# A change to a kernel

A Trainium2 kernel in raw Bass. Each change is traced through the code before it is run; then its result is given, and at the end why.

## The inputs

From the reference program:

~~~python
D_MODEL = 1024
BATCH = 1
SEQ = 1024
DEPTH = 1
D_MIX = D_MODEL
D_CONV = D_MIX // 2
CONV_GROUPS = 8
CONV_WIDTH = 31
D_HGRN = D_MIX - D_CONV
HGRN_HEADS = 4
HGRN_HEAD_DIM = D_HGRN // HGRN_HEADS
HGRN_CHUNK = 64
D_IN = 2 * D_CONV + 4 * D_HGRN
PEER_HEADS = 8
PEER_KEY_DIM = 256
PEER_N_KEYS = 128
PEER_N_EXPERTS = PEER_N_KEYS * PEER_N_KEYS
PEER_TOPK = 16
PEER_BLOCK = 128
EPS = 1e-6
kernel_name = "hybrid_conv_hgrn2_peer_block"
_drawn_inputs = setup_inputs
def setup_inputs(seed: int = 0) -> dict:
    key = jax.random.key(seed)
    ks = jax.random.split(key, 16)
    f32 = jnp.float32
    nrm = lambda k, shp, sc: jax.random.normal(k, shp, f32) * sc
    return {
        "x": jax.random.normal(ks[0], (BATCH, SEQ, D_MODEL), f32),
        "norm_mix_g": 1.0 + nrm(ks[1], (DEPTH, D_MODEL), 0.02),
        "w_in": nrm(ks[2], (DEPTH, D_MODEL, D_IN), D_MODEL ** -0.5),
        "conv_w": nrm(ks[3], (DEPTH, CONV_WIDTH, D_CONV), CONV_WIDTH ** -0.5),
        "conv_b": nrm(ks[4], (DEPTH, D_CONV), 0.02),
        "conv_norm_g": 1.0 + nrm(ks[5], (DEPTH, D_CONV), 0.02),
        "conv_norm_b": nrm(ks[6], (DEPTH, D_CONV), 0.02),
        "hgrn_lb_logits": nrm(ks[7], (DEPTH + 1, D_HGRN), 0.1),
        "hgrn_norm_g": 1.0 + nrm(ks[8], (DEPTH, D_HGRN), 0.02),
        "w_out": nrm(ks[9], (DEPTH, D_MIX, D_MODEL), D_MIX ** -0.5),
        "norm_ffn_g": 1.0 + nrm(ks[10], (DEPTH, D_MODEL), 0.02),
        "peer_w_query": nrm(ks[11], (DEPTH, D_MODEL, PEER_HEADS * PEER_KEY_DIM), D_MODEL ** -0.5),
        "peer_sub_keys": nrm(ks[12], (DEPTH, PEER_HEADS, 2, PEER_N_KEYS, PEER_KEY_DIM // 2),
                             (PEER_KEY_DIM // 2) ** -0.5),
        "peer_u": nrm(ks[13], (DEPTH, PEER_N_EXPERTS, D_MODEL), D_MODEL ** -0.5),
        "peer_v": nrm(ks[14], (DEPTH, PEER_N_EXPERTS, D_MODEL), 0.5),
        "final_norm_g": 1.0 + nrm(ks[15], (D_MODEL,), 0.02),
    }
def setup_inputs(seed=0):
    import zlib
    import numpy as np
    out = dict(_drawn_inputs(seed))
    spreads = {}
    factors = {}
    for name, (base, spread) in spreads.items():
        noise = np.random.default_rng([zlib.crc32(name.encode()), seed]).standard_normal(out[name].shape)
        drawn = base * np.exp(spread * noise) if base else spread * noise
        out[name] = __import__('jax').numpy.asarray(drawn.astype(out[name].dtype))
    for name, factor in factors.items():
        out[name] = (out[name] * factor).astype(out[name].dtype)
    return out
~~~

## The kernel

This version passes the check below. Parts that the changes do not touch are left out, as marked.

~~~python
from contextlib import ExitStack
import concourse.bass as bass
from concourse import mybir
from concourse.bass import IndirectOffsetOnAxis, ds
P = 128
T = 1024
D = 1024
TB = T // P
KC = D // P
HALF = 512
NH = T // HALF
CG = 4
# ... lines 13 to 30 left out
NSTAT = 16
# ... lines 32 to 87 left out
class NormSplit:
    def __init__(self, done, turn, src, scaled, small, psum, banks, ident, gain, xh, xl):
        self.first = TB * turn
        self.src, self.scaled, self.psum, self.banks = src, scaled, psum, banks
        self.ident, self.gain, self.xh, self.xl = ident, gain, xh, xl
        self.ss, self.ms, self.rms, self.rstd = (small[:, TB * i:TB * (i + 1)] for i in range(4))
# ... lines 94 to 96 left out
    def signals(sems):
        return [sems(f"norm_{n}") for n in ("sq", "ms", "rms", "rstd", "scaled", "tp", "hi", "lo")]
# ... lines 99 to 107 left out
    def root(self, act, t):
        act.wait_ge(self.ms_done, self.first + t + 1)
        act.activation(self.rms[:, t:t + 1], self.ms[:, t:t + 1], ACT.Sqrt).then_inc(self.rms_done, 1)
# ... lines 111 to 120 left out
    def scale(self, dve, t):
        dve.wait_ge(self.rms_done, self.first + t + 1)
        dve.reciprocal(self.rstd[:, t:t + 1], self.rms[:, t:t + 1]).then_inc(self.rstd_done, 1)
        dve.wait_ge(self.rstd_done, self.first + t + 1)
        dve.scalar_tensor_tensor(out=self.scaled[:, t % 3, :], in0=self.src[:, t, :], scalar=self.rstd[:, t:t + 1],
# ... lines 126 to 187 left out
def hybrid_block(nc, x, const_f, const_b, const_m, const_e, params, mix_g, ffn_g, w_stream, w_v, w_out, w_q,
                 keys, u_t, u_rows, v_t, final_g, out, gates, acts, normed):
    top = ExitStack()
    with top:
# ... lines 192 to 195 left out
        psum = top.enter_context(nc.psum_tensor("psum", [P, 8, HALF], F32))
        cf = sb(top, "cf", [P, 3 * P + TOPK], F32)
        ident, group_mean, stat = cf[:, 0:P], cf[:, P:2 * P], cf[:, 2 * P:3 * P]
# ... lines 199 to 223 left out
        with ExitStack() as outer:
            region_k = sb(outer, "region_k", [P, 8, T], F32)
            region_w = sb(outer, "region_w", [P, 8, T], F32)
            with ExitStack() as ctx:
                shared = mixer(nc, ctx, sb, sems, psum, region_x, region_y, region_k, region_w, ident, group_mean,
                               stat, const_b, const_m, param, lbs, ring_in, w_stream, w_v, w_out, acts)
                project_out(nc, ctx, sb, sems, norms, psum, region_x, region_y, region_k, region_w, shared, param, const_e,
                            acts, ident, stat, x, x_in, gain_in, const_in, ffn_g, small, normed, ring_q, w_q)
# ... lines 232 to 275 left out
def mixer(nc, ctx, sb, sems, psum, region_x, y, region_k, region_w, ident, group_mean, stat, const_b, const_m,
# ... lines 277 to 318 left out
    with nc.Block() as blk:
        @blk.sync
        def _(sp):
# ... lines 322 to 335 left out
            def put(j):
                sp.wait_ge(wo_lo, j + 1)
                sp.dma_start(stash[j, :, 0:HALF], wo_h[:, j % 2, :].bitcast(F32)).then_inc(wo_out[j % 2], 16)
                sp.dma_start(stash[KC + j, :, 0:HALF], wo_l[:, j % 2, :].bitcast(F32)).then_inc(wo_out[j % 2], 16)
# ... lines 340 to 353 left out
        def _(pe):
            begin(pe, proj)
            def turns(first, end, before_v, skip=0):
                with pe.Fori(first, end) as turn:
                    for s in range(2):
                        pe.wait_ge(w_lo, BASE + item(turn, s, before_v) + 1)
                        for h in range(NH):
                            b = 2 * s + h
                            cols = slice(h * HALF, (h + 1) * HALF)
# ... lines 363 to 383 left out
        def _(act):
# ... lines 385 to 387 left out
            def slices(turn, first, body, ahead, before_v, skip=0):
                for s in range(2):
                    for h in range(NH):
# ... lines 391 to 396 left out
            def forget(ps, c, h):
                act.activation(logf[:, ds(c, 1), h * HALF:(h + 1) * HALF], ps, ACT.Sigmoid, scale=BACK)
                return act.activation(key[:, ds(c, 1), h * HALF:(h + 1) * HALF], ps, ACT.Sigmoid, scale=-BACK)
            def gate(ps, c, h):
                return act.activation(glu[:, ds(c, 1), PAD + h * HALF:PAD + (h + 1) * HALF], ps, ACT.Sigmoid,
                                      scale=BACK)
            def silu_to(buf):
                return lambda ps, c, h: act.activation(buf[:, ds(c, 1), h * HALF:(h + 1) * HALF], ps, ACT.Silu,
# ... lines 405 to 466 left out
        def _(dve):
# ... lines 468 to 481 left out
            def gated(pair, s):
                turn = AS[pair]
                for h in range(NH):
# ... lines 485 to 487 left out
                    a = glu[:, 2 * pair + s, PAD + h * HALF:PAD + (h + 1) * HALF]
# ... lines 489 to 493 left out
            def taps(pair, start, end):
                first = pair * 2 * TAPS
                with dve.Fori(start, end) as tap:
# ... lines 497 to 547 left out
    def gate_half(n):
        c, h = divmod(n, NH)
        return G[0] + c // 2, c % 2, c, slice(h * HALF, (h + 1) * HALF)
    def unit(buf, n):
        c, h = divmod(n, NH)
        return buf[:, c, h * HALF:(h + 1) * HALF]
# ... lines 554 to 564 left out
    with nc.Block() as blk:
# ... lines 566 to 626 left out
        def _(act):
# ... lines 628 to 663 left out
            for n in range(TB):
# ... lines 665 to 668 left out
                if n in (NH, 2 * NH):
                    ring.high(act, n // NH - 1, first_g + 1)
# ... lines 671 to 673 left out
        def _(pool):
            begin(pool, [k_mul])
            ring.low(pool, 0, item(G[0], 0, False))
            for n in range(TB):
# ... lines 678 to 693 left out
                if n in (NH, 2 * NH):
                    s = n // NH - 1
# ... lines 696 to 698 left out
        def _(pe):
            begin(pe, [sc_mm, kt_mm, u_mm, o_mm])
            pe.wait_ge(init, BASE + 1)
            def gate_part(n, first, end):
# ... lines 703 to 707 left out
                for k in range(first, end):
# ... lines 709 to 713 left out
                if end == KC:
# ... lines 715 to 731 left out
                    last.then_inc(sc_mm, 1)
                    if l < G_FIRST:
                        gate_part(n, l, l + 1)
                pe.wait_ge(k_mul, BASE + n * (LV + 2) + (LV + 2))
                pe.wait_ge(kt_ok, BASE + n)
                for hh in range(CG):
                    last = pe.transpose(bank(2)[:, hh, :], k_end[:, hh, :], ident)
                last.then_inc(kt_mm, 1)
                pe.wait_ge(kt_ok, BASE + n + 1)
                pe.wait_ge(s_ok, BASE + 2 * n)
                for c in range(2):
                    r = slice(c * CHUNK, (c + 1) * CHUNK)
                    for hh in range(CG):
                        last = pe.matmul(bank(3 + c)[:, hh, :], k_end_t[r, hh, :], v_blk[r, hh, :],
                                         start=True, stop=True)
                    last.then_inc(u_mm, 1)
                pe.wait_ge(sc_ok, BASE + n * (LV + 1) + (LV + 1))
                pe.matmul(psum[:, C_BANK, :], group_mean, unit(y, n), start=True, stop=True).then_inc(c_mm, 1)
                pe.wait_ge(o_ok, BASE + n)
                for hh in range(CG):
                    pe.matmul(bank(5)[:, hh, :], v_blk[:, hh, :], att[:, hh, :], start=(hh == 0), stop=False,
                              skip_group_check=True)
                pe.wait_ge(q_mul, BASE + n * (LV + 1) + (LV + 1))
                for c in range(2):
                    if c == 1:
                        gate_part(n, G_FIRST, KC)
                    pe.wait_ge(s_ok, BASE + 2 * n + c)
                    for hh in range(CG):
                        last = pe.matmul(bank(5)[:, hh, c * CHUNK:(c + 1) * CHUNK], state[c][:, hh, :],
                                         q_beg[:, hh, c * CHUNK:(c + 1) * CHUNK], start=False,
                                         stop=(c == 1), skip_group_check=True)
                    last.then_inc(o_mm, 1)
    return glu, gte, hg_flat, spare, hgrn_gain, wo_in
def project_out(nc, ctx, sb, sems, norms, psum, region_x, y, region_k, region_w, shared, param, const_e, stash, ident, stat,
                x, x_in, gain_in, const_in, ffn_g, small, normed, ring, w_q):
    glu, gte, hg_flat, spare, hgrn_gain, wo_in = shared
    h_acc = region_x
    xh, xl = halves(y)
    yh, yl = halves(region_k)
    oh, ol = halves(region_w)
    sq_hgrn, sq_conv = region_k[:, 0:CG, :], region_k[:, CG:2 * CG, :]
    scaled = hg_flat[:, :].rearrange("p (s n) -> p s n", s=3)
    gain = spare[:, :]
    spread = glu[0:NSTAT, 0, 0:2 * CG * P].rearrange("p (c n) -> p c n", n=P)
    rstd = glu[0:NSTAT, 1, 0:T]
    (stat_mm, root_ok, rstd_ok, spread_mm, scaled_ok, gated_ok, gate_ok, silu_ok, hi_ok, low_dve, low_pool, o_mm,
     h_ok, normed_out) = (sems(f"po_{n}") for n in (
         "stat_mm", "root", "rstd", "spread_mm", "scaled", "gated", "gate", "silu", "hi", "low_dve", "low_pool",
         "mm", "h_ok", "normed_out"))
    n = NormSplit(norms, 1, h_acc, scaled, small, psum, (0, 1, 2, 3), ident, gain, xh, xl)
    ORDER = [*range(CG, 2 * CG), *range(CG)]
    UNITS = [(c, h) for h in range(NH) for c in ORDER]
    PER_HALF = len(ORDER)
    def at(buf, unit):
        c, h = unit
        return buf[:, c, h * HALF:(h + 1) * HALF]
    def squares(c, h):
        if c >= CG:
            return at(sq_hgrn, (c - CG, h))
        u = NH * c + h
        return sq_conv[:, :, u * P:(u + 1) * P]
    def place(i):
        return sum(c >= CG for c, _ in UNITS[:i]), sum(c < CG for c, _ in UNITS[:i])
    with nc.Block() as blk:
        @blk.sync
        def _(sp):
            sp.dma_start(glu[0:NSTAT, 0, 0:2 * CG * P], const_e).then_inc(const_in, 16)
            for half in range(2):
                k = slice(half * KC // 2, (half + 1) * KC // 2)
                for i, (part, first) in enumerate(((oh, 0), (ol, KC))):
                    sp.dma_start(part[:, k, :].bitcast(F32), stash[first + k.start:first + k.stop, :, 0:HALF].rearrange(
                        "j p n -> p j n")).then_inc(wo_in[i], 16)
            for i in range(TB // 2):
                load_pair(sp, h_acc, x, x_in, i)
                if i == 0:
                    sp.dma_start(gain, ffn_g).then_inc(gain_in, 16)
            ring.first_load(sp, w_q)
            for t in range(GATHERED):
                sp.wait_ge(n.scaled_done, n.first + t + 1)
                sp.dma_start(normed[t, :, :], scaled[:, t, :]).then_inc(normed_out, 16)
# ... lines 812 to 820 stand in the diff
                for i in range(start, end):
                    c, h = UNITS[i]
                    pe.wait_ge(rstd_ok, h + 1)
                    if i >= 4:
# ... lines 825 to 833 stand in the diff
                half = t // (TB // NH)
                rows = slice(t * P, (t + 1) * P)
                pe.wait_ge(low_dve, (half + 1) * CG)
                pe.wait_ge(low_pool, (half + 1) * CG)
                for h in range(2):
# ... lines 839 to 844 stand in the diff
                        pe.matmul(a, yh[:, k, rows], oh[:, k, cols], start=(k == 0), stop=False)
                        pe.matmul(a, yh[:, k, rows], ol[:, k, cols], start=False, stop=False)
                        last = pe.matmul(a, yl[:, k, rows], oh[:, k, cols], start=False, stop=(k == KC - 1))
                    last.then_inc(o_mm, 1)
                    if t == 0:
                        spreads(PER_HALF + 4 * h, PER_HALF + 4 * h + 4)
                if t == 1:
                    pe.wait_ge(scaled_ok, len(UNITS))
                if t >= 1:
                    n.transpose(pe, t - 1)
            n.transpose(pe, TB - 1)
        @blk.scalar
        def _(act):
            g, b = param("conv_g"), param("conv_nb")
            def high(i):
                c, h = UNITS[i]
                hgrn, conv_units = place(i)
                if c >= CG:
                    act.wait_ge(gated_ok, hgrn + 1)
                else:
                    act.wait_ge(silu_ok, conv_units + 1)
                act.activation(at(yh, (c, h)), at(y, (c, h)), ACT.Copy,
                               scale=1.0 if c >= CG else XS).then_inc(hi_ok, 1)
            def shape(i):
                c, h = UNITS[i]
                if c < CG:
                    act.wait_ge(scaled_ok, i + 1)
                    act.activation(at(y, (c, h)), at(y, (c, h)), ACT.Silu, scale=g[:, c:c + 1],
# ... lines 873 to 881 stand in the diff
                for i in range(first, first + PER_HALF):
                    shape(i)
                    if i > first:
                        high(i - 1)
                high(first + PER_HALF - 1)
            ring.first_high(act)
            for t in range(TB):
                act.wait_ge(h_ok, 2 * t + 2)
                if t == 3:
                    act.wait_ge(normed_out, 16 * GATHERED)
                n.square(act, t)
                n.root(act, t)
                if t == 1:
                    act.wait_ge(low_dve, NH * CG)
                    act.wait_ge(low_pool, NH * CG)
                if t >= 1:
                    n.high(act, t - 1)
            n.high(act, TB - 1)
        @blk.vector
        def _(dve):
            def gate(i):
                c, h = UNITS[i]
                if c >= CG:
                    dve.wait_ge(scaled_ok, i + 1)
                    dve.wait_ge(gate_ok, h * CG + c - CG + 1)
                    dve.scalar_tensor_tensor(out=at(y, (c, h)), in0=at(y, (c, h)),
                                             scalar=hgrn_gain[:, c - CG:c - CG + 1], in1=at(gte, (c - CG, h)),
                                             op0=ALU.mult, op1=ALU.mult).then_inc(gated_ok, 1)
            def low(i):
                if UNITS[i][0] < CG:
                    dve.wait_ge(hi_ok, i + 1)
                    dve.scalar_tensor_tensor(out=at(yl, UNITS[i]), in0=at(y, UNITS[i]), scalar=XS,
                                             in1=at(yh, UNITS[i]), op0=ALU.mult, op1=ALU.subtract).then_inc(
                                                 low_dve, 1)
            for h in range(NH):
                dve.wait_ge(root_ok, h + 1)
                a = rstd[:, h * HALF:(h + 1) * HALF]
                dve.reciprocal(a, a).then_inc(rstd_ok, 1)
                first, end = h * PER_HALF, (h + 1) * PER_HALF
                for i in range(first, end):
                    dve.wait_ge(spread_mm, i + 1)
                    dve.tensor_tensor(at(y, UNITS[i]), at(y, UNITS[i]), psum[:, i % 4, :],
                                      ALU.mult).then_inc(scaled_ok, 1)
                    if i > first:
                        gate(i - 1)
                    if i >= first + 3:
                        low(i - 3)
                for i in range(end - 3, end):
                    low(i)
            for t in range(TB):
                dve.wait_ge(x_in[t // 2], 32)
                for h in range(2):
                    i = 2 * t + h
                    dve.wait_ge(o_mm, i + 1)
                    a = h_acc[:, t, h * HALF:(h + 1) * HALF]
                    dve.scalar_tensor_tensor(out=a, in0=psum[:, 4 + i % 4, :], scalar=BACK, in1=a, op0=ALU.mult,
                                             op1=ALU.add).then_inc(h_ok, 1)
                n.mean(dve, t)
                if t == 0:
                    dve.wait_ge(gain_in, 32)
                n.scale(dve, t)
                if t >= 1:
                    n.low(dve, t - 1)
            n.low(dve, TB - 1)
        @blk.gpsimd
        def _(pool):
            for i, unit in enumerate(UNITS):
                if unit[0] >= CG:
                    pool.wait_ge(hi_ok, i + 1)
                    pool.tensor_tensor(at(yl, unit), at(y, unit), at(yh, unit), ALU.subtract).then_inc(low_pool, 1)
            ring.first_low(pool)
def queries(nc, ctx, sb, sems, psum, xh, xl, ring, w_q, next_ring, u_t, keys, scores):
    wh, wl, w_lo = ring.wh, ring.wl, ring.w_lo
    qt = sb(ctx, "qt", [P, 2, T], F32)
    kt = sb(ctx, "kt", [P, HP, NK], F32)
    k_in = sems("keys_in")
    q_mm, q_ok, s_mm, s_ok = (sems(f"qu_{n}") for n in ("q_mm", "q_ok", "s_mm", "s_ok"))
    PAIRS = HP // 2
    with nc.Block() as blk:
        @blk.sync
        def _(sp):
            sp.dma_start(kt[:, :, :], keys).then_inc(k_in, 16)
            with sp.Fori(1, PAIRS) as pair:
# ... lines 965 to 970 left out
        def _(pe):
            begin(pe, [q_mm, s_mm], FOUR)
            with pe.Fori(0, PAIRS) as pair:
                for s in range(2):
                    pe.wait_ge(w_lo, FOUR + 2 * pair + s + 1)
                    for h in range(NH):
                        b = 2 * s + h
                        cols = slice(h * HALF, (h + 1) * HALF)
# ... lines 979 to 986 left out
                for s in range(2):
                    for h in range(NH):
# ... lines 989 to 992 left out
                        for j in range(4):
                            last = pe.matmul(psum[:, 4 + b, j * P:(j + 1) * P],
                                             qt[:, s, h * HALF + j * P:h * HALF + (j + 1) * P],
# ... lines 996 to 999 left out
        def _(act):
            begin(act, [q_ok], FOUR)
            def body(pair, next_high):
                for s in range(2):
                    for h in range(NH):
# ... lines 1005 to 1007 left out
                        act.activation(qt[:, s, h * HALF:(h + 1) * HALF], psum[:, b, :], ACT.Copy,
# ... lines 1009 to 1020 left out
        def _(dve):
            begin(dve, [s_ok], FOUR)
            with dve.Fori(0, PAIRS) as pair:
                for s in range(2):
                    for h in range(NH):
# ... lines 1026 to 1033 left out
def select_and_activate(nc, ctx, sb, sems, psum, scores, ident, iota16, const_b, xh, xl, ring, u_t, gates, acts, rows,
# ... lines 1035 to 1108 left out
    def slots(eng, pick, spread, between=None, unroll=None, few=None, last=None):
        for j in range(PICK):
            pick(j, j % 2, 0, j)
        for start, end, body in (((1, TB, pick),) if few is None else (
                (1, FEW_TURNS, few), (FEW_TURNS, ALL_TURNS, pick))):
            with eng.Fori(start, end) as n:
# ... lines 1115 to 1145 left out
    with nc.Block() as blk:
# ... lines 1147 to 1318 left out
        def _(dve):
# ... lines 1320 to 1340 left out
            def search(n, groups):
# ... lines 1342 to 1370 left out
                for first, end, width, at in ((0, WIDE, TOPK, 0), (WIDE, TOPK, NARROW, WIDE * TOPK)):
                    shape = [P, HEADS, end - first, width]
                    last = dve.tensor_tensor(
                        cand[:, :, at:at + (end - first) * width].rearrange("p h (a b) -> p h a b", b=width),
                        a[:, :, first:end, :].to_broadcast(shape), two[:, :, 1:2, 0:width].to_broadcast(shape), ALU.add)
# ... lines 1376 to 1470 left out
def combine(nc, ctx, sb, sems, psum, h_acc, region_y, buffers, u_rows, v_t, normed, rows, row_gate, dot,
# ... lines 1472 to 1490 left out
    CHUNKS_U, CHUNKS_V = ((0, 3), (3, 6), (6, 8), (8, 10)), ((0, 3), (3, 6), (6, 9), (9, 11))
# ... lines 1492 to 1510 left out
    ss, rms, rstd = (small[:, TB * i:TB * (i + 1)] for i in range(3))
# ... lines 1512 to 1539 left out
    with nc.Block() as blk:
# ... lines 1541 to 1561 left out
        def _(pe):
            def body(g, par, half, of_u):
                pe.wait_ge(v_lo, CPG * g + CPG)
                pe.wait_ge(w_lo, CPG * g + CPG)
                for o in range(O):
                    rows, cols = slice((o // 2) * P, (o // 2 + 1) * P), slice((o % 2) * HALF, (o % 2 + 1) * HALF)
# ... lines 1568 to 1578 left out
        def _(act):
# ... lines 1580 to 1593 left out
            for i, t in enumerate(TILES):
# ... lines 1595 to 1601 left out
                act.activation(rms[:, t:t + 1], ss[:, t:t + 1], ACT.Sqrt, scale=1.0 / D,
                               bias=EPS).then_inc(rms_ok, 1)
        @blk.gpsimd
        def _(pool):
            def body(g, par, half, of_u):
# ... lines 1607 to 1632 left out
                def gather(i):
                    start, end = (CHUNKS_U if of_u else CHUNKS_V)[i]
                    if not is_first(g):
                        ahead = min(end, N_U) if at_switch(g) else end
                        after(pool, row_used, used(g - 1, of_u or at_switch(g)) + ahead)
                        pool.tensor_tensor(spare[:, 2 + i:3 + i], zero[:, :], zero[:, :], ALU.add)
                    for j in range(start, end):
# ... lines 1640 to 1669 left out
        def _(dve):
# ... lines 1671 to 1695 left out
            def finish(i):
                t = TILES[i]
                dve.wait_ge(rms_ok, i + 1)
                dve.reciprocal(rstd[:, t:t + 1], rms[:, t:t + 1]).then_inc(rs_ok, 1)
                dve.wait_ge(rs_ok, i + 1)
                dve.scalar_tensor_tensor(out=h_acc[:, t, :], in0=total(t), scalar=rstd[:, t:t + 1],
# ... lines 1702 to 1749 left out
def _layout(i):
# ... lines 1751 to 1755 left out
    belongs = np.zeros((NSTAT, 2 * CG, P), f)
# ... lines 1757 to 1760 left out
    size = np.full((NSTAT, 1, 1), GROUP, f)
    size[2 * CG:] = P
    stat = (belongs / size).transpose(2, 1, 0).reshape(P, 2 * CG * NSTAT)
# ... lines 1764 to 1776 left out
    w_v = w_in[:, :, 4].reshape(KC // 2, 2, P, HALF).transpose(0, 2, 1, 3).reshape(KC // 2, P, D)
# ... lines 1778 to 1782 left out
    return {
        "x": c(np.asarray(i["x"]).reshape(T, D)),
        "const_f": c(np.concatenate([eye, groups, stat, iota16], axis=1)),
        "const_b": c(np.concatenate([iota, restart], axis=1)),
        "const_m": c(np.concatenate(masks, axis=1).astype(np.int32)),
        "const_e": c(belongs.reshape(NSTAT, 2 * CG * P)),
# ... lines 1789 to 1816 left out
~~~

## The check

Each version is built for the chip and then run in the instruction-level simulator with its race detector on. The run must end, and the outputs must be finite and agree with the reference within bounds. A version can fail by a data race, a semaphore race, a deadlock, NaN or inf, wrong values, a read of memory that it has not written, or a refusal by the build. The simulator fills memory that was never written with NaN and refuses most reads of bytes that still belong to an earlier tile.

## Change 1, to the kernel above

~~~diff
--- before.py
+++ after.py
@@ -812,9 +812,9 @@
             sp.wait_ge(normed_out, 16 * GATHERED)
         @blk.tensor
         def _(pe):
-            for h in range(NH):
+            def stats(h):
                 for c in range(2 * CG):
-                    last = pe.matmul(psum[0:NSTAT, 4 + h, :], stat[:, c * NSTAT:(c + 1) * NSTAT], squares(c, h),
+                    last = pe.matmul(psum[0:NSTAT, 6 + h, :], stat[:, c * NSTAT:(c + 1) * NSTAT], squares(c, h),
                                      start=(c == 0), stop=(c == 2 * CG - 1))
                 last.then_inc(stat_mm, 1)
             def spreads(start, end):
@@ -825,9 +825,11 @@
                         pe.wait_ge(scaled_ok, i - 3)
                     pe.matmul(psum[:, i % 4, :], spread[:, c, :], rstd[:, h * HALF:(h + 1) * HALF], start=True,
                               stop=True).then_inc(spread_mm, 1)
+            stats(0)
             pe.wait_ge(const_in, 48)
-            spreads(0, PER_HALF)
-            pe.wait_ge(root_ok, NH)
+            spreads(0, 4)
+            stats(1)
+            spreads(4, PER_HALF)
             for i in range(2):
                 pe.wait_ge(wo_in[i], 16 * (KC // 2) + 16 * 2)
             for t in range(TB):
@@ -839,6 +841,8 @@
                     i = 2 * t + h
                     cols = slice(h * HALF, (h + 1) * HALF)
                     a = psum[:, 4 + i % 4, :]
+                    if i == 2:
+                        pe.wait_ge(root_ok, NH)
                     if i >= 4:
                         pe.wait_ge(h_ok, i - 3)
                     for k in range(KC):
@@ -873,9 +877,8 @@
                                    bias=b[:, c:c + 1]).then_inc(silu_ok, 1)
             for h in range(NH):
                 act.wait_ge(stat_mm, h + 1)
-                act.activation(rstd[:, h * HALF:(h + 1) * HALF], psum[0:NSTAT, 4 + h, :], ACT.Sqrt,
+                act.activation(rstd[:, h * HALF:(h + 1) * HALF], psum[0:NSTAT, 6 + h, :], ACT.Sqrt,
                                bias=EPS).then_inc(root_ok, 1)
-            for h in range(NH):
                 first = h * PER_HALF
                 for c in range(CG):
                     act.activation(at(gte, (c, h)), at(gte, (c, h)), ACT.Silu).then_inc(gate_ok, 1)
~~~

### Trace

**Step 1. The diff, hunk by hunk.**
- Hunk 1 (PE): the loop over `h` becomes `stats(h)`. The output moves from PSUM bank `4 + h` to `6 + h`. It reads `squares(c, h)` and increments `stat_mm`.
- Hunk 2 (PE): the order becomes `stats(0)`, `const_in`, `spreads(0, 4)`, `stats(1)`, `spreads(4, PER_HALF)`. The wait on `root_ok` is removed here.
- Hunk 3 (PE): the wait `root_ok >= NH` reappears at `i == 2`, the first projection into bank 6.
- Hunk 4 (ACT): the roots read bank `6 + h`. The two `h` loops are merged, so half 0's gates, shapes and highs now precede the wait for `stat_mm` 2.

**Step 2. PSUM banks 4 to 7.** Does a projection overwrite a statistic before ACT has read it? Projections use `psum[:, 4 + i % 4, :]`, so i = 0, 1, 2, 3 take banks 4, 5, 6, 7. Statistics now lie in banks 6 and 7. Trips i = 0 and 1 touch neither. At i = 2, `pe.wait_ge(root_ok, NH)` requires both Sqrt reads to be complete, which covers i = 3 too. From i = 4 on, `h_ok >= i - 3` guards reuse, e.g. i = 6 waits for 3, which is projection 2 drained from bank 6. `stats(1)` writes bank 7 and ACT's first Sqrt reads bank 6; these are different banks. Spreads use banks 0 to 3. Closed by the moved wait.

**Step 3. Can the new order hang?** `UNITS` is c = 4, 5, 6, 7, 0, 1, 2, 3 for h = 0 (units 0 to 7), then the same for h = 1 (8 to 15).
- PE: `stats(0)` gives `stat_mm` 1; ACT gives `root_ok` 1; DVE gives `rstd_ok` 1; `spreads(0, 4)` runs.
- `stats(1)` waits on nothing. `spreads(4, 8)` waits for `scaled_ok` 1 to 4, which DVE supplies from `spread_mm` 1 to 4.
- ACT finishes half 0, then meets `stat_mm` 2, already issued by PE, and gives `root_ok` 2.
- DVE finishes `low(5)` to `low(7)` on `hi_ok` 6 to 8, then waits for `root_ok` 2.
- PE at t = 0 waits for `low_dve` 4 and `low_pool` 4, both half 0 products. `spreads(8, 12)` waits for `rstd_ok` 2, reachable because ACT needs nothing more from PE.

No cycle appears.

**Step 4. Half-0 rstd against half 1.** ACT's second Sqrt writes `rstd` columns 512 to 1023, while half-0 spreads read columns 0 to 511. Those are disjoint, and unit 8 waits for `rstd_ok >= 2`. Closed.

**Step 5. What does `stats(1)` read, and who may write it?** The stationary operand is `stat`. The moving operand is `squares(c, 1)`:
- `sq_hgrn, sq_conv = region_k[:, 0:CG, :], region_k[:, CG:2 * CG, :]`.
- For c = 4 to 7 it reads region_k chunks 0 to 3, fp32 columns 512 to 1023.
- For c = 0 to 3, u = 2c + 1 = 1, 3, 5, 7, so it reads chunks 4 to 7, columns 128–255, 384–511, 640–767 and 896–1023.

The same buffer is the split activation: `yh, yl = halves(region_k)`. Thus `high` on ACT and `low` on DVE and Pool overwrite region_k. Before the change, ACT waited for `stat_mm` 1 and 2 before any `high`, so all squares had been consumed. After it, `high` for half 0 follows only `stat_mm` 1.

**Step 6. Does anything else hold those writes until `stats(1)` is done?** Follow unit 0 (c = 4, h = 0).
- PE issues `spreads(0, 4)`, raising `spread_mm` to 4 before `stats(1)`.
- DVE scales unit 0 after `spread_mm` 1 and unit 1 after 2, then runs `gate(0)`. Its `gate_ok` 1 comes from ACT's own Silu. `gated_ok` becomes 1.
- ACT at i = 1: `shape(1)` does nothing, as c = 5; then `high(0)` waits for `gated_ok >= 1` and writes `at(yh, (4, 0))`.
- Likewise `high(1)` and `high(2)` follow `gated_ok` 2 and 3, reached with `spread_mm` 4 at most.
- At i = 4, `shape(4)` (c = 0) waits for `scaled_ok >= 5`, which needs `spread_mm` 5, issued after `stats(1)`. So `high(3)` and later are ordered behind it; the Trainium skill's TensorE page says matmuls complete in program order.

Units 0, 1 and 2 therefore have no ordering against `stats(1)`. Pool's `low` for them waits only for `hi_ok` 1, 2 and 3, so it is unordered too.

**Step 7. Do the bytes really overlap?** The body of `halves` is left out. The printed `part[:, k, :].bitcast(F32)` is matched with `HALF` fp32 columns, so each chunk of a part is 1024 two-byte values, contiguous, 2048 bytes. Two natural layouts follow.
- Parts side by side within each 4096-byte chunk: `yh[:, 4, 0:512]` is chunk 4, fp32 columns 0 to 255. `stats(1)` reads chunk 4 columns 128 to 255 at u = 1. `yl` for unit 0 is columns 512 to 767, against the read of 640 to 767.
- Parts as two blocks of four chunks: `yh[:, 5, 0:512]` is chunk 2, columns 512 to 767, against the `sq_hgrn` read of columns 512 to 1023. `yl[:, 4, 0:512]` is chunk 6, columns 0 to 255, against 128 to 255.

Either way a write for units 0 to 2 hits squares that `stats(1)` still has to read. The half split of columns does not help: the squares are fp32 and `sq_conv` is packed by u, whereas the parts are two-byte.

**Step 8. Remaining places.** `y` is region_y, so the in-place scaling does not touch the squares. The gate Silu writes `gte`, which is not region_k by the printed names. Operand kinds are unchanged, so nothing new meets a build rule.

**Step 9. Weighing.** The PSUM move and the waits hold, and no deadlock is seen. The fault is write-after-read on region_k: `stats(1)` on PE against `high(0)` to `high(2)` on ACT and their `low` on Pool, with no semaphore between them. Altered statistics could also give wrong values for half 1, but that depends on timing, whereas the missing order exists on every schedule. The forecast is that the race detector reports it first.

Verdict before the run: it fails with a data race (chance of passing: 4 in 100).

### Result

The version failed with a data race.

~~~text
RaceCondition: Single-core race (core 0)
WRITE(region_k) without proper synchronization with prior op READ(region_k) which is PE instruction #1653, but this WRITE is only synchronized with PE instructions through #1650.
Prior Instruction I-3265 :  PE Matmult out=[dt.float32@psum_set+3584:[[4096, 16], [1, 512]]] in=[dt.float32@region_k_set+4224:[[8192, 128], [1024, 4], [1, 128]], dt.float32@cf_set+256:[[400, 128], [1, 16]]] start_tensor_calc=True stop_tensor_calc=False tile_size=(128, 32) tile_position=(0, 0) 
Current Instruction I-4152 :  PL TensorTensor wait:S[po_hi]>=1 out=[dt.float16@region_k_set+12288:[[16384, 128], [1, 512]]] in=[dt.float32@region_y_set+4096:[[8192, 128], [1, 512]], dt.float16@region_k_set+4096:[[16384, 128], [1, 512]]] op=AluOpType.subtract  update:S[po_low_pool]++1
~~~

## Trying a fix

Steps 5 to 7 found this: prior PE #1653 is the first matmul of `stats(1)` (bank 7, `u` = 1); the current Pool write is unit 0's `low` at `po_hi` 1. A repair must hold every half-0 `high` for `stat_mm` 2; Pool and DVE inherit that through `hi_ok`.

~~~diff
--- before.py
+++ after.py
@@ -883,4 +883,5 @@
                 for c in range(CG):
                     act.activation(at(gte, (c, h)), at(gte, (c, h)), ACT.Silu).then_inc(gate_ok, 1)
+                act.wait_ge(stat_mm, NH)
                 for i in range(first, first + PER_HALF):
                     shape(i)
~~~

ACT now waits for the last matmul of `stats(1)` before any `high`, so all writes of `yh` and `yl` follow the squares' last read. PE reaches that matmul after `spreads(0, 4)`, which need only `root_ok` 1 through `rstd_ok` 1, both supplied earlier; no cycle arises. In half 1 the wait is already met. The interleaved order and the moved banks stay. A hidden second race remains possible, but none appears in the printed lines. Chance of passing: 93 in 100.

The patched version passed the check.

The pass confirms that the wait cures the race; it says nothing of a chip, where the patched version was not run. "must hold every half-0 `high`" is too strong: `high(3)` onward already follows `stats(1)`, and `high(0)` writes none of the squares that `stats(1)` reads, though its `low` on Pool does, so the patch gives up overlapping `high(0)` with `stats(1)`. "need only `root_ok` 1" is false too: `pe.wait_ge(const_in, 48)` precedes those spreads.

## Why change 1 failed

Engines run in parallel and only semaphores order them, as the Trainium skill's overview states, so one engine may overwrite bytes that another reads only behind a wait, direct or through other engines, that covers the last read of them. Before the change, ACT waited for both `stat_mm` counts ahead of its first `high`, and Pool followed through `hi_ok`. A chip has the same hazard; whether its timing would corrupt values was not run.

The trace in hindsight. Steps 5 and 6 decided it and hold. The list in Step 9 is too wide: of `high(0)` to `high(2)`, only `high(1)` writes squares that `stats(1)` still has to read, while all three `low` writes on Pool do. Step 7 rested on the left-out body of `halves`. The message settles it: yh at fp16 4096 and yl at 12288 give the two-block layout, so the yl overlap computed there, chunk 6 columns 128 to 255, is the reported one. In that layout unit 1's yh write, chunk 2 columns 512 to 767, hits the squares of c = 6. Step 8's remark on `gte` rests on left-out lines.

To carry over. When a producer loop is split so that one half's consumers start earlier, check in bytes whether they overwrite aliased inputs that the other half still reads, and which semaphore wait formerly covered both halves.
